# A change to a kernel

A Trainium2 kernel in raw Bass. Each change is traced through the code before it is run; then its result is given, and at the end why.

## The inputs

From the reference program:

~~~python
D_MODEL = 1024
BATCH = 1
SEQ = 256
DEPTH = 2
GRID_W = 64
CTX_LEN = 256
CHUNK = 128
Q_BLOCK = 128
RET_HEADS = 4
RET_DK = 32
RET_DV = 64
GLA_HEADS = 4
GLA_DK = 32
GLA_DV = 64
GLA_LOWRANK = 16
GLA_TAU = 16.0
DIFF_HEADS = 4
DIFF_DH = 64
ROPE_BASE = 10000.0
D_MIX = RET_HEADS * RET_DV + GLA_HEADS * GLA_DV + 2 * DIFF_HEADS * DIFF_DH
IN_WIDTHS = (RET_HEADS * RET_DK, RET_HEADS * RET_DK, RET_HEADS * RET_DV, RET_HEADS * RET_DV,
             GLA_HEADS * GLA_DK, GLA_HEADS * GLA_DK, GLA_HEADS * GLA_DV, GLA_HEADS * GLA_DV, GLA_LOWRANK,
             2 * DIFF_HEADS * DIFF_DH, 2 * DIFF_HEADS * DIFF_DH, 2 * DIFF_HEADS * DIFF_DH)
N_IN = 3088
N_EXPERTS = 64
TOP_K = 6
N_GROUPS = 8
TOPK_GROUPS = 4
D_EXPERT = 256
D_SHARED = 256
ROUTED_SCALE = 2.5
MOE_BLOCK = 128
EPS = 1e-6
kernel_name = 'hybrid_ret_gla_diffattn_moe_dit_block'
_drawn_inputs = setup_inputs
def setup_inputs(seed: int = 0) -> dict:
    key = jax.random.key(seed)
    ks = jax.random.split(key, 32)
    f32 = jnp.float32
    L, D = DEPTH, D_MODEL
    nrm = lambda k, shape, s: jax.random.normal(k, shape, f32) * s
    gamma = 1.0 - 2.0 ** (-5.0 - jnp.arange(RET_HEADS, dtype=f32))
    ret_logit0 = jnp.log(gamma) - jnp.log1p(-gamma)
    return {
        'x': nrm(ks[0], (BATCH, SEQ, D), 1.0),
        'c': nrm(ks[1], (BATCH, D), 1.0),
        'ctx': nrm(ks[2], (BATCH, CTX_LEN, D), 1.0),
        'c_ctx': nrm(ks[3], (D,), 1.0),
        'w_mod': nrm(ks[4], (L, D, 6 * D), 0.5 * D ** -0.5),
        'b_mod': nrm(ks[5], (L, 6 * D), 0.01),
        'g_pre_mix': 1.0 + nrm(ks[6], (L, D), 0.05),
        'g_post_mix': 1.0 + nrm(ks[7], (L, D), 0.05),
        'g_pre_ffn': 1.0 + nrm(ks[8], (L, D), 0.05),
        'g_post_ffn': 1.0 + nrm(ks[9], (L, D), 0.05),
        'w_in': nrm(ks[10], (L, D, N_IN), D ** -0.5),
        'w_out': nrm(ks[11], (L, D_MIX, D), D_MIX ** -0.5),
        'ret_decay_logit': ret_logit0[None, None, :] + nrm(ks[12], (L, 2, RET_HEADS), 0.1),
        'gla_w_gate': nrm(ks[13], (L, 2, GLA_LOWRANK, GLA_HEADS * GLA_DK), GLA_LOWRANK ** -0.5),
        'gla_b_gate': nrm(ks[14], (L, 2, GLA_HEADS * GLA_DK), 0.1),
        'gla_norm_g': 1.0 + nrm(ks[15], (L, GLA_DV), 0.05),
        'diff_lambda': nrm(ks[16], (L, 4, DIFF_DH), 0.1),
        'diff_norm_g': 1.0 + nrm(ks[17], (L, 2 * DIFF_DH), 0.05),
        'w_router': nrm(ks[18], (L, D, N_EXPERTS), D ** -0.5),
        'router_bias': nrm(ks[19], (L, N_EXPERTS), 0.01),
        'w_exp_gate': nrm(ks[20], (L, N_EXPERTS, D, D_EXPERT), D ** -0.5),
        'w_exp_up': nrm(ks[21], (L, N_EXPERTS, D, D_EXPERT), D ** -0.5),
        'w_exp_down': nrm(ks[22], (L, N_EXPERTS, D_EXPERT, D), D_EXPERT ** -0.5),
        'w_sh_gate': nrm(ks[23], (L, D, D_SHARED), D ** -0.5),
        'w_sh_up': nrm(ks[24], (L, D, D_SHARED), D ** -0.5),
        'w_sh_down': nrm(ks[25], (L, D_SHARED, D), D_SHARED ** -0.5),
    }
def setup_inputs(seed=0):
    import zlib
    import numpy as np
    out = dict(_drawn_inputs(seed))
    spreads = {}
    factors = {}
    for name, (base, spread) in spreads.items():
        noise = np.random.default_rng([zlib.crc32(name.encode()), seed]).standard_normal(out[name].shape)
        drawn = base * np.exp(spread * noise) if base else spread * noise
        out[name] = __import__('jax').numpy.asarray(drawn.astype(out[name].dtype))
    for name, factor in factors.items():
        out[name] = (out[name] * factor).astype(out[name].dtype)
    return out
~~~

## The kernel

This version passes the check below. Parts that the changes do not touch are left out, as marked.

~~~python
import math
from contextlib import ExitStack
import numpy as np
import concourse.bass as bass
from concourse import mybir
D = 1024
P = 128
KO = D // P
DEPTH = 2
SEQ = 256
CTX = 256
TOK = SEQ + CTX
TILES = TOK // P
# ... lines 14 to 20 left out
LOWRANK = 16
SLOTS = 64
SLOTW = 3 * KO * DE
NSLOT = 4
# ... lines 25 to 31 left out
IN_LOADS = ((0, 768), (768, 768), (1536, 528), (2064, 512), (2576, 512))
# ... lines 33 to 45 left out
        quarter, half = dh // 4, dh // 2
        dd = i % dh
        which, w = dd // half, dd % half
# ... lines 49 to 88 left out
COFF, _at = {}, 0
for _k, _v in CONSTS.items():
    COFF[_k] = (_at, _v.shape[1])
    _at += _v.shape[1]
CWIDTH = _at
def hybrid_block(nc, x, c, ctx, c_ctx, w_mod, b_mod, g_pre_mix, g_post_mix, g_pre_ffn, g_post_ffn,
# ... lines 95 to 101 left out
    def sem(name):
        if name not in sems:
            sems[name] = stack.enter_context(nc.semaphore(name))
        return sems[name]
    def sb(name, width, dt=f32, parts=P):
        return stack.enter_context(nc.sbuf_tensor(name, [parts, width], dt))
    def nt_of(l):
        return TILES if l < DEPTH - 1 else 2
    with stack:
# ... lines 111 to 113 left out
        qkreg = sb("qkreg", SLOTW)
        vreg = sb("vreg", SLOTW)
        areg = sb("areg", SLOTW)
        tmp = sb("tmp", 4096)
# ... lines 118 to 123 left out
        glag = sb("glag", DEPTH * 64)
        diffg = sb("diffg", DEPTH * 128)
# ... lines 126 to 132 left out
        st = sb("st", 384)
        glrT = areg[0:LOWRANK + 1, 6144 - TOK:6144]
# ... lines 135 to 143 left out
        eps = sb("eps", 1)
# ... lines 145 to 148 left out
        ident = const("ident")
        h2d = [nc.dram_tensor(f"h2_rows{l}", (nt_of(l) * P, D), f32).ap() for l in range(DEPTH)]
        yd = [nc.dram_tensor(f"expert_rows{l}", ((NE + extra_blocks(nt_of(l) * P)) * SLOTS, D), f32).ap()
              for l in range(DEPTH)]
        xgb = [hreg[:, i * D:(i + 1) * D] for i in range(2)]
        xTb = [hreg[:, (2 + i) * D:(3 + i) * D] for i in range(2)]
        yb = [tmp[:, i * 512:(i + 1) * 512] for i in range(NSLOT)]
        silub, hidb, hidTb = ([tmp[:, at + i * P:at + (i + 1) * P] for i in range(2)] for at in (2048, 2304, 2560))
        NBACK = 8
        backb = [(vreg[:, i * D:(i + 1) * D] if i < 6 else qkreg[:, (i - 4) * D:(i - 3) * D]) for i in range(NBACK)]
        Xt = X[:, :].rearrange("p (t d) -> p t d", t=TILES)
        hT = hreg[:, :].rearrange("p (k t) -> p k t", k=KO)
        mix = hreg[:, :].rearrange("p (t d) -> p t d", t=TILES)
        mixT = areg[:, 0:TILES * D].rearrange("p (k t) -> p k t", k=KO)
        slot = [wreg[:, 0:SLOTW], wreg[:, SLOTW:2 * SLOTW], qkreg[:, :], vreg[:, :]]
        qk = qkreg[:, :].rearrange("p (n t) -> p n t", t=TOK)
        RQ, RK, GQ, GK, DQ, DK = 0, 1, 2, 3, 4, 8
        vv = vreg[:, :].rearrange("p (n t w) -> p n t w", n=3, w=512)
        bc = qkreg[:, :].rearrange("p (v s d) -> p v s d", v=3, d=D)
        vec = vecs[:, :].rearrange("p (l n k) -> p l n k", l=DEPTH, k=KO)
        mods = modc[:, :].rearrange("p (l j k s) -> p l j k s", l=DEPTH, j=6, s=2)
        modb = [tmp[:, 3072 + i * P:3072 + (i + 1) * P] for i in range(2)]
        SH1, SC1, GT1, SH2, SC2, GT2 = range(6)
# ... lines 172 to 189 left out
        def bank_of(pe, key, pool="g"):
            b = pools[pool][turn[pool] % len(pools[pool])]
            turn[pool] += 1
            where[key] = (b, uses[b])
            if uses[b]:
                pe.wait_ge(free[b], uses[b])
            uses[b] += 1
            return bank[b]
        def done(ins, key):
            ins.then_inc(full[where[key][0]], 1)
        def product(eng, key):
            b, n = where[key]
            eng.wait_ge(full[b], n + 1)
            return bank[b]
        def release(ins, key):
            ins.then_inc(free[where[key][0]], 1)
        def taken(eng, key):
            b, n = where[key]
            eng.wait_ge(free[b], n + 1)
        def ge(eng, s, v):
            if not (isinstance(v, int) and v <= 0):
                eng.wait_ge(s, v)
        class Chain:
            def __init__(self, eng, name):
                self.eng, self.s, self.n = eng, sem(name), 0
            def __call__(self, ins):
                self.n += 1
                ins.then_inc(self.s, 1)
                self.eng.wait_ge(self.s, self.n)
# ... lines 219 to 221 left out
            def wait(self):
                if self.n:
                    self.eng.wait_ge(self.s, self.n)
        BOOT_LOADS = 26
        def boot(eng):
            eng.wait_ge(sem("boot_loaded"), 16 * BOOT_LOADS)
        def static_loads(l):
            return [("mod", n, i) for n in ([0] if l == 0 else []) for i in range(12)] + \
# ... lines 230 to 247 stand in the diff
            return (0, 1) if l < DEPTH - 1 else (0,)
        def x_ready(eng, l, t):
            if l == 0:
                boot(eng)
            else:
                eng.wait_ge(sem(f"x_done{l - 1}"), t + 1)
        @block.tensor
        def _(pe):
            mm, tr = nc.tensor.matmul, nc.tensor.transpose
            pe.wait_ge(sem("cond_done"), 1)
            for l in range(DEPTH):
                nt = nt_of(l)
                ntok = nt * P
                mcol = mods[:, l]
# ... lines 262 to 278 left out
                if l == 0:
                    for i in range(12):
                        mod_rows(0, 0, i)
                        if i == 0:
                            boot(pe)
# ... lines 284 to 300 stand in the diff
                        last = mm(b[0:n, 0:cols], w[:, k, col:col + n], hT[:, k, 0:cols], start=(k == 0), stop=(k == KO - 1))
                    done(last, key)
                def project(w, col, t, key, cols=512):
                    b = bank_of(pe, key)
                    for k in range(KO):
# ... lines 306 to 322 stand in the diff
                            rope(RK)
                    elif i == 2:
                        project_T(w, 0, LOWRANK, ("glr", l))
# ... lines 326 to 338 left out
                pe.wait_ge(sem(f"ones_row{l}"), 16)
# ... lines 340 to 446 left out
                def diff_scores(t, h):
                    k0 = 0 if t < 2 else SEQ
                    for m in range(2):
                        b = bank_of(pe, ("ds", l, t, h, m))
# ... lines 451 to 456 stand in the diff
                    if h == 0:
                        bank_of(pe, ("do", l, t), "l")
                    ob = bank[where[("do", l, t)][0]]
# ... lines 460 to 472 left out
                for u, (t, h) in enumerate(units):
# ... lines 474 to 480 left out
                    done(last, ("wt", l, u))
                    if l + 1 < DEPTH and u < 12:
# ... lines 483 to 499 stand in the diff
                        for i in range(4):
                            last = mm(b[:, i * P:(i + 1) * P], mcol[:, j, half * 4 + i, s:s + 1].to_broadcast([P, P]),
                                      ident, start=True, stop=True)
                        done(last, key + (half,))
# ... lines 504 to 512 stand in the diff
                    for half in range(2):
                        b = bank_of(pe, ("t3", l, t, half))
                        hv = tmp[:, (t % 2) * D:(t % 2 + 1) * D].rearrange("p (n k) -> p n k", k=KO)
                        for i in range(4):
# ... lines 517 to 528 stand in the diff
                    taken(pe, ("t3", l, t, 0))
                    taken(pe, ("t3", l, t, 1))
# ... lines 531 to 649 left out
        def _(sp):
# ... lines 651 to 655 left out
            sp.dma_start(cr[:, 0, :], c[0].rearrange("(p k) -> p k", k=KO)).then_inc(sem("cond_loaded"), 16)
            sp.dma_start(cr[:, 1, :], c_ctx.rearrange("(p k) -> p k", k=KO)).then_inc(sem("cond_loaded"), 16)
            def boot_loads():
# ... lines 659 to 673 left out
                    load(retl[:, l * 8:(l + 1) * 8], ret_decay_logit[l].rearrange("a b -> (a b)").partition_broadcast(P))
                load(hreg[:, 0:len(LEVELS) * P], level_masks)
# ... lines 676 to 689 stand in the diff
                    elif kind == "in":
                        col, width = IN_LOADS[i]
                        sp.dma_start(to[:, 0:KO * width].rearrange("p (k n) -> p k n", k=KO),
                                     w_in[l].rearrange("(p k) n -> p k n", k=KO)[:, :, col:col + width]).then_inc(s, 16)
# ... lines 694 to 696 left out
                    else:
                        for dst, src in ((to[:, 0:2048], w_sh_gate[l].rearrange("(p k) n -> p (k n)", k=KO)),
# ... lines 699 to 705 stand in the diff
                        sp.dma_start(slot[j][:, at:at + 2048], w[l, bass.ds(e, 1)].rearrange("o (p k) n -> p (o k n)", k=KO))\
                            .then_inc(sem(f"we{l}_{j}_loaded"), 16)
                    sp.dma_start(slot[j][:, 4096:6144].rearrange("p (m n) -> p m n", m=2), w_exp_down[l, bass.ds(e, 1)].rearrange("o (m p) n -> p (o m) n", m=2))\
                        .then_inc(sem(f"we{l}_{j}_loaded"), 16)
                product(sp, ("m", l, 1, nt - 1))
                expert(0, 0)
                sp.wait_ge(sem(f"h2_{l}"), nt)
# ... lines 713 to 717 left out
                with sp.Fori(1, HAND) as g:
                    for j in range(NSLOT):
                        sp.wait_ge(sem(f"down{l}"), (g - 1) * NSLOT + j + 1)
                        expert(g * NSLOT + j, j)
                sp.wait_ge(sem(f"routed{l}"), 1)
# ... lines 723 to 732 left out
            sp.wait_ge(sem("stored"), 32)
        @block.scalar
        def _(act):
            A = nc.scalar.activation
            chain = Chain(act, "act_chain")
# ... lines 738 to 744 left out
            A(lamt[:, 4:8], lamt[:, 0:4], ACT.Exp).then_inc(sem("boot_exps"), 1)
            act.wait_ge(sem("boot_ready"), 1)
            for l in range(DEPTH):
# ... lines 748 to 750 left out
                def copy(out_, in_, key, scale=1.0, func=ACT.Copy):
                    release(A(out_, in_, func, scale=scale), key)
                def root_mean_square(src, junk, s, name):
# ... lines 754 to 769 stand in the diff
                        b = product(act, key)
# ... lines 771 to 789 stand in the diff
                for n in range(4):
# ... lines 791 to 803 stand in the diff
                for v in list(range(NL)) + ["x"]:
                    n = NL if v == "x" else v
# ... lines 806 to 814 left out
                for h in range(4):
# ... lines 816 to 822 left out
                    A(E4[:, 3, :], dist, ACT.Exp, scale=nlb, bias=c256b).then_inc(sem(f"ret_E{l}"), 1)
# ... lines 824 to 826 left out
                def exps(u):
# ... lines 828 to 831 left out
                    for m in range(2):
                        key = ("ds", l, t, h, m)
                        act.wait_ge(sem(f"diff_max{l}"), u + 1)
                        last = A(tmp[:, (u % 2) * 1024 + m * 512:(u % 2) * 1024 + m * 512 + nk], product(act, key)[:, 0:nk],
                                 ACT.Exp, scale=DIFF_SCALE, bias=st[:, 64 + 8 * u + m:65 + 8 * u + m],
                                 accum_out=st[:, 66 + 8 * u + m:67 + 8 * u + m])
# ... lines 838 to 843 stand in the diff
                        exps(u + 1)
                    nk = TOK if t < 2 else CTX
                    key = ("wt", l, u)
                    b = product(act, key)
                    if u >= 2:
                        if units[u - 2][1] == 3:
                            product(act, ("do", l, units[u - 2][0]))
# ... lines 851 to 878 stand in the diff
                        copy(dst.rearrange("p (n k) -> p k n", k=KO)[:, half * 4:half * 4 + 4, :],
                             product(act, k)[:, :].rearrange("p (k n) -> p k n", k=4), k)
# ... lines 881 to 885 left out
                for v, j in enumerate((GT1, SC2, SH2)):
# ... lines 887 to 892 stand in the diff
                    taken(act, ("m", l, 0, t))
# ... lines 894 to 916 left out
                def gate(b, j):
                    act.wait_ge(sem(f"gate_up{l}"), b + 1)
                    ge(act, sem(f"hidden{l}"), b - 1)
                    A(silub[j % 2], bank[2 + j % 2][:, 0:P], ACT.Silu).then_inc(sem(f"gated{l}"), 1)
                def store(b, j):
                    ge(act, sem(f"y_out{l}"), b + 1)
                    for half in range(2):
                        act.dma_start(yd[l][bass.ds(b * SLOTS, SLOTS), half * 512:(half + 1) * 512],
                                      yb[j][half * SLOTS:(half + 1) * SLOTS, :]).then_inc(sem(f"y_stored{l}_{j}"), 16)
# ... lines 926 to 937 left out
                store(ng * NSLOT - 1, NSLOT - 1)
# ... lines 939 to 947 stand in the diff
            TT, TS, STT = V.tensor_tensor, V.tensor_scalar, V.scalar_tensor_tensor
            link = Chain(dve, "dve_chain")
            def total(out_, in_):
                return V.tensor_reduce(out_, in_, AX.X, ALU.add)
            V.memset(cond[:, :], 0.0).then_inc(sem("cond_padded"), 1)
            V.memset(eps[:, :], EPS)
            V.memset(areg[:, 0:512], 0.0).then_inc(sem("zeroed"), 1)
# ... lines 955 to 961 left out
            total(lamt[:, 0:4], prod4).then_inc(sem("boot_sums"), 1)
# ... lines 963 to 965 left out
            lnz = small[:, 0:16].rearrange("p (l a h) -> p l a h", l=DEPTH, a=2)
# ... lines 967 to 975 left out
            V.tensor_copy(lamt[:, 12:13], lamt[:, 8:9]).then_inc(sem("boot_ready"), 1)
            for l in range(DEPTH):
                nt = nt_of(l)
# ... lines 979 to 985 stand in the diff
                        product(dve, ("t1", l, t - 2, 1))
                    TS(tmp[:, (t % 2) * D:(t % 2 + 1) * D], Xt[:, t, :], st[:, 32 + t:33 + t], None, ALU.mult)\
                        .then_inc(sem(f"xn1_{l}"), 1)
# ... lines 989 to 1002 left out
                def mod_gains(n):
                    for i in range(12):
                        taken(dve, ("modt", n, i))
                    for j, g in ((SC1, 0), (GT1, 1), (SC2, 2), (GT2, 3)):
# ... lines 1007 to 1023 stand in the diff
                    part = tmp[:, 2048 + 256 * (i % 2):2304 + 256 * (i % 2)]
                    c_, s_ = (const("cos_r"), const("sin_r")) if n < 4 else (const("cos_d"), const("sin_d"))
                    release(TT(part, b[:, 0:SEQ], s_, ALU.mult), key)
                    link(TT(qk[:, n, 0:SEQ], qk[:, n, 0:SEQ], c_, ALU.mult))
                    taken(dve, key)
# ... lines 1029 to 1037 stand in the diff
                for h in range(4):
                    key = ("gs", l, "d", h)
# ... lines 1040 to 1088 left out
                for h in range(4):
# ... lines 1090 to 1098 left out
                    V.tensor_copy(lamt[:, 13:14], lamt[:, 8:9]).then_inc(sem(f"ret_D{l}"), 1)
# ... lines 1100 to 1109 left out
                def maxima(u):
# ... lines 1111 to 1113 left out
                    for m in range(2):
                        b = product(dve, ("ds", l, t, h, m))
# ... lines 1116 to 1121 stand in the diff
                        maxima(u + 1)
                    if l + 1 < DEPTH and 1 <= u <= 12:
# ... lines 1124 to 1131 left out
                    link(TS(st[:, o + 7:o + 8], st[:, o + 7:o + 8], lamt[:, 8 + l:9 + l], None, ALU.mult))
                    p0 = tmp[:, (u % 2) * 1024:(u % 2) * 1024 + nk]
# ... lines 1134 to 1162 stand in the diff
                        taken(dve, ("bc", l, j, s, 1))
                for t in range(nt):
# ... lines 1165 to 1168 left out
                    TT(Xt[:, t, :], Xt[:, t, :], mix[:, t, :], ALU.add).then_inc(sem(f"x_mid{l}"), 1)
# ... lines 1170 to 1176 left out
                    TT(h2, h2, bc[:, 2, s, :], ALU.add).then_inc(sem(f"h2_{l}"), 1)
# ... lines 1178 to 1310 left out
                def hidden_T(b, j):
                    ge(dve, sem(f"hidT{l}"), b + 1)
                    ge(dve, sem(f"down{l}"), b - 1)
                    V.tensor_copy(hidTb[j % 2], bank[4 + j % 2][:, 0:P]).then_inc(sem(f"hidT_copied{l}"), 1)
                def y_out(b, g, j):
                    ge(dve, sem(f"down{l}"), b + 1)
                    ge(dve, sem(f"y_stored{l}_{j}"), g * 32)
                    V.tensor_copy(yb[j], bank[6 + j % 2][:, :]).then_inc(sem(f"y_out{l}"), 1)
# ... lines 1319 to 1330 left out
                group(0)
                with dve.Fori(1, ng) as g:
# ... lines 1333 to 1338 stand in the diff
                    for k in range(TOPK):
                        i = t * TOPK + k
                        dve.wait_ge(sem(f"back{l}_{i % NBACK}"), 16 * (i // NBACK + 1))
# ... lines 1342 to 1357 stand in the diff
            pool.wait_ge(sem("zeroed"), 1)
            pool.wait_ge(sem("modded0"), 1)
            for l in range(DEPTH):
                n = extra_blocks(nt_of(l) * P) * SLOTS // P
                pool.dma_start(yd[l][NE * SLOTS:, :].rearrange("(p n) (h a) -> p (n h) a", p=P, h=2),
                               areg[:, 0:512].unsqueeze(1).to_broadcast([P, 2 * n, 512])).then_inc(sem("cleared"), 16)
# ... lines 1364 to 1417 left out
~~~

## The check

Each version is built for the chip and then run in the instruction-level simulator with its race detector on. The run must end, and the outputs must be finite and agree with the reference within bounds. A version can fail by a data race, a semaphore race, a deadlock, NaN or inf, wrong values, a read of memory that it has not written, or a refusal by the build. The simulator fills memory that was never written with NaN and refuses most reads of bytes that still belong to an earlier tile.

## Change 1, to the kernel above

~~~diff
--- before.py
+++ after.py
@@ -230,18 +230,28 @@
                 [("in", l, i) for i in range(len(IN_LOADS))] + \
                 [("mod", n, i) for n in range(l + 1, min(l + 2, DEPTH)) for i in range(12)] + \
                 [("out", l, 0), ("out", l, 1), ("sh", l, 0)]
+        def placed(l):
+            held, out_ = {}, []
+            for m, item in enumerate(static_loads(l)):
+                s = item[2] % NSLOT if item[:2] == ("mod", 0) else m % 2
+                out_.append((item, s, held.get(s)))
+                held[s] = item
+            return out_
         def loaded(eng, l, item):
-            loads = static_loads(l)
-            n = loads.index(item)
-            dmas = sum(3 if loads[m][0] == "sh" else 1 for m in range(n % 2, n + 1, 2))
-            eng.wait_ge(sem(f"w{l}_{n % 2}_loaded"), 16 * dmas)
-            return slot[n % 2]
+            dmas = 0
+            place = {i: s for i, s, _ in placed(l)}
+            for i, s, _ in placed(l):
+                dmas += (3 if i[0] == "sh" else 1) * (s == place[item])
+                if i == item:
+                    break
+            eng.wait_ge(sem(f"w{l}_{s}_loaded"), 16 * dmas)
+            return slot[s]
         def last_use(item):
             kind, l, i = item
             if kind == "mod":
                 return "modp", l, i
             if kind == "in":
-                return (("v", l, 0, 3), ("v", l, 1, 3), ("qk", l, DQ + 3), ("qk", l, DK + 3), ("v", l, 2, 3))[i]
+                return (("qk", l, RK), ("v", l, 1, 3), ("qk", l, DQ + 3), ("qk", l, DK + 3), ("v", l, 2, 3))[i]
             return "m", l, i, nt_of(l) - 1
         block = stack.enter_context(nc.Block())
         def streams(l):
@@ -284,17 +294,6 @@
                         else:
                             mod_turned(0, i - 1)
                     mod_turned(0, 11)
-                for t in range(TILES):
-                    pe.wait_ge(sem(f"xn1_{l}"), t + 1)
-                    for half in range(2):
-                        b = bank_of(pe, ("t1", l, t, half))
-                        xn = tmp[:, (t % 2) * D:(t % 2 + 1) * D].rearrange("p (n k) -> p n k", k=KO)
-                        for i in range(4):
-                            last = tr(b[:, i * P:(i + 1) * P], xn[:, :, half * 4 + i], ident)
-                        done(last, ("t1", l, t, half))
-                for t in range(TILES):
-                    taken(pe, ("t1", l, t, 0))
-                    taken(pe, ("t1", l, t, 1))
                 def project_T(w, col, n, key, cols=TOK):
                     b = bank_of(pe, key)
                     for k in range(KO):
@@ -306,17 +305,33 @@
                         last = mm(b[:, 0:cols], hT[:, k, t * P:(t + 1) * P], w[:, k, col:col + cols],
                                   start=(k == 0), stop=(k == KO - 1))
                     done(last, key)
+                w_first = loaded(pe, l, ("in", l, 0))[:, 0:KO * IN_LOADS[0][1]].rearrange("p (k n) -> p k n", k=KO)
+                def first_values(t):
+                    taken(pe, ("t1", l, t, 0))
+                    taken(pe, ("t1", l, t, 1))
+                    project(w_first, 2 * P, t, ("v", l, 0, t), 512 if t < nt else 256)
+                for t in range(TILES):
+                    pe.wait_ge(sem(f"xn1_{l}"), t + 1)
+                    for half in range(2):
+                        b = bank_of(pe, ("t1", l, t, half))
+                        xn = tmp[:, (t % 2) * D:(t % 2 + 1) * D].rearrange("p (n k) -> p n k", k=KO)
+                        for i in range(4):
+                            last = tr(b[:, i * P:(i + 1) * P], xn[:, :, half * 4 + i], ident)
+                        done(last, ("t1", l, t, half))
+                    if t:
+                        first_values(t - 1)
+                first_values(TILES - 1)
                 def rope(n):
                     taken(pe, ("qk", l, n))
                     b = bank_of(pe, ("rope", l, n))
                     done(mm(b[:, 0:SEQ], const("perm_r" if n < 4 else "perm_d"), qk[:, n, 0:SEQ],
                             start=True, stop=True), ("rope", l, n))
                 for i, (_, width) in enumerate(IN_LOADS):
-                    w = loaded(pe, l, ("in", l, i))[:, 0:KO * width].rearrange("p (k n) -> p k n", k=KO)
+                    w = (loaded(pe, l, ("in", l, i)) if i else slot[0])[:, 0:KO * width].rearrange("p (k n) -> p k n", k=KO)
                     if i < 2:
                         project_T(w, 0, P, ("qk", l, 2 * i), ntok)
                         project_T(w, P, P, ("qk", l, 2 * i + 1))
-                        for t in range(TILES):
+                        for t in range(TILES if i else 0):
                             project(w, 2 * P, t, ("v", l, i, t), 512 if t < nt else 256)
                         if i == 0:
                             rope(RQ)
@@ -451,6 +466,14 @@
                         r = slice(64 * m, 64 * m + 64)
                         done(mm(b[:, 0:TOK - k0], qk[r, DQ + h, t * P:(t + 1) * P], qk[r, DK + h, k0:TOK],
                                 start=True, stop=True), ("ds", l, t, h, m))
+                def mix_T(t):
+                    pe.wait_ge(sem(f"mixed{l}"), t + 1)
+                    for half in range(2):
+                        b = bank_of(pe, ("t2", l, t, half))
+                        mv = mix[:, t, :].rearrange("p (n k) -> p n k", k=KO)
+                        for i in range(4):
+                            last = tr(b[:, i * P:(i + 1) * P], mv[:, :, half * 4 + i], ident)
+                        done(last, ("t2", l, t, half))
                 def diff_out(u):
                     t, h = units[u]
                     kts = (0, 1, 2, 3) if t < 2 else (2, 3)
@@ -483,17 +506,11 @@
                         mod_rows(l, l + 1, u)
                     if l + 1 < DEPTH and 0 < u <= 12:
                         mod_turned(l + 1, u - 1)
+                    if h == 3 and t:
+                        mix_T(t - 1)
                     if u:
                         diff_out(u - 1)
                 diff_out(len(units) - 1)
-                for t in range(nt):
-                    pe.wait_ge(sem(f"mixed{l}"), t + 1)
-                    for half in range(2):
-                        b = bank_of(pe, ("t2", l, t, half))
-                        mv = mix[:, t, :].rearrange("p (n k) -> p n k", k=KO)
-                        for i in range(4):
-                            last = tr(b[:, i * P:(i + 1) * P], mv[:, :, half * 4 + i], ident)
-                        done(last, ("t2", l, t, half))
                 def broadcast(j, s, key):
                     for half in range(2):
                         b = bank_of(pe, key + (half,))
@@ -504,9 +521,6 @@
                 for j in (GT1, SC2, SH2):
                     for s in streams(l):
                         broadcast(j, s, ("bc", l, j, s))
-                for t in range(nt):
-                    taken(pe, ("t2", l, t, 0))
-                    taken(pe, ("t2", l, t, 1))
                 w2 = [loaded(pe, l, ("out", l, half))[:, 0:4096].rearrange("p (k n) -> p k n", k=KO) for half in range(2)]
                 def h2_T(t):
                     pe.wait_ge(sem(f"h2_{l}"), t + 1)
@@ -517,12 +531,16 @@
                             last = tr(b[:, i * P:(i + 1) * P], hv[:, :, half * 4 + i], ident)
                         done(last, ("t3", l, t, half))
                 for t in range(nt):
+                    taken(pe, ("t2", l, t, 0))
+                    taken(pe, ("t2", l, t, 1))
                     for half in range(2):
                         b = bank_of(pe, ("m", l, half, t))
                         for k in range(KO):
                             last = mm(b[:, :], mixT[:, k, t * P:(t + 1) * P], w2[half][:, k, :], start=(k == 0), stop=(k == KO - 1))
                         done(last, ("m", l, half, t))
-                    if t:
+                    if t == 0:
+                        mix_T(nt - 1)
+                    else:
                         h2_T(t - 1)
                 h2_T(nt - 1)
                 for t in range(nt):
@@ -676,14 +694,14 @@
                 assert n[0] == BOOT_LOADS
             for l in range(DEPTH):
                 nt = nt_of(l)
-                loads = static_loads(l)
-                for m, item in enumerate(loads):
-                    if m >= 2:
-                        product(sp, last_use(loads[m - 2]))
+                for m, (item, s_, before) in enumerate(placed(l)):
+                    if before:
+                        product(sp, last_use(before))
                     elif l:
                         sp.wait_ge(sem(f"down{l - 1}"), ng_before * NSLOT)
+                        sp.wait_ge(sem(f"added{l - 1}"), 1 + 7 * m)
                     kind, lw, i = item
-                    to, s = slot[m % 2], sem(f"w{l}_{m % 2}_loaded")
+                    to, s = slot[s_], sem(f"w{l}_{s_}_loaded")
                     if kind == "mod":
                         sp.dma_start(to[:, 0:4096].rearrange("p (k n) -> p k n", k=KO),
                                      w_mod[lw].rearrange("(p k) n -> p k n", k=KO)[:, :, i * 512:(i + 1) * 512]).then_inc(s, 16)
@@ -699,7 +717,7 @@
                                          (to[:, 2048:4096], w_sh_up[l].rearrange("(p k) n -> p (k n)", k=KO)),
                                          (to[:, 4096:6144], w_sh_down[l].rearrange("(p m) n -> p (m n)", m=2))):
                             sp.dma_start(dst, src).then_inc(s, 16)
-                    if l == 0 and m == 1:
+                    if l == 0 and m == 3:
                         boot_loads()
                 def expert(e, j):
                     for at, w in ((0, w_exp_gate), (2048, w_exp_up)):
@@ -754,16 +772,10 @@
                     chain(A(junk, src, ACT.Square, accum_out=st[:, s:s + 1]))
                     A(st[:, s + 1:s + 2], st[:, s:s + 1], ACT.Sqrt, scale=1.0 / D, bias=eps[:, 0:1])\
                         .then_inc(sem(name), 1)
-                for t in range(TILES):
+                def stats(l, t):
                     x_ready(act, l, t)
                     root_mean_square(Xt[:, t, :], tmp[:, 2048:3072], 2 * t, f"rms1_{l}")
-                ones_at = COFF["ones"][0]
-                act.dma_start(glrT[LOWRANK:LOWRANK + 1, :].rearrange("o (n a) -> o n a", a=P),
-                              consts[0:1, ones_at:ones_at + P].unsqueeze(1).to_broadcast([1, TILES, P]))\
-                    .then_inc(sem(f"ones_row{l}"), 16)
-                act.wait_ge(sem(f"modded{l}"), 1)
-                mcol = mods[:, l]
-                for t in range(TILES):
+                def enter(l, t):
                     s = 0 if t < 2 else 1
                     for half in range(2):
                         key = ("t1", l, t, half)
@@ -771,19 +783,37 @@
                         for i in range(4):
                             k = half * 4 + i
                             last = A(hT[:, k, t * P:(t + 1) * P], b[:, i * P:(i + 1) * P], ACT.Identity,
-                                     scale=mcol[:, SC1, k, s:s + 1], bias=mcol[:, SH1, k, s:s + 1])
+                                     scale=mods[:, l, SC1, k, s:s + 1], bias=mods[:, l, SH1, k, s:s + 1])
                         release(last, key)
-                def read_v(i, t):
+                def read_v(l, i, t):
                     key = ("v", l, i, t)
                     b = product(act, key)
-                    if t < nt:
+                    if t < nt_of(l):
                         A(vv[:, i, t, 256:512], b[:, 256:512], ACT.Silu)
                     copy(vv[:, i, t, 0:256], b[:, 0:256], key)
+                def enter_tile(l, t):
+                    enter(l, t)
+                    if t:
+                        read_v(l, 0, t - 1)
+                    if t == TILES - 1:
+                        read_v(l, 0, t)
+                def row_of_ones(l):
+                    ones_at = COFF["ones"][0]
+                    act.dma_start(glrT[LOWRANK:LOWRANK + 1, :].rearrange("o (n a) -> o n a", a=P),
+                                  consts[0:1, ones_at:ones_at + P].unsqueeze(1).to_broadcast([1, TILES, P]))\
+                        .then_inc(sem(f"ones_row{l}"), 16)
+                if l == 0:
+                    for t in range(TILES):
+                        stats(0, t)
+                    row_of_ones(0)
+                    act.wait_ge(sem("modded0"), 1)
+                    for t in range(TILES):
+                        enter_tile(0, t)
                 for i in range(2):
                     copy(qk[:, 2 * i, 0:ntok], product(act, ("qk", l, 2 * i))[:, 0:ntok], ("qk", l, 2 * i), GLA_SCALE if i else 1.0)
                     copy(qk[:, 2 * i + 1, :], product(act, ("qk", l, 2 * i + 1))[:, :], ("qk", l, 2 * i + 1), 1.0 if i else RET_SCALE)
-                    for t in range(TILES):
-                        read_v(i, t)
+                    for t in range(TILES if i else 0):
+                        read_v(l, i, t)
                 copy(glrT[0:LOWRANK, :], product(act, ("glr", l))[0:LOWRANK, :], ("glr", l))
                 for n in range(4):
                     copy(qk[:, DQ + n, 0:ntok], product(act, ("qk", l, DQ + n))[:, 0:ntok], ("qk", l, DQ + n))
@@ -791,13 +821,12 @@
                     copy(qk[:, DK + n, :], product(act, ("qk", l, DK + n))[:, :], ("qk", l, DK + n))
                 for t in range(TILES):
                     copy(vv[:, 2, t, :], product(act, ("v", l, 2, t))[:, :], ("v", l, 2, t))
+                lnz = tmp[:, 1024:2048]
                 for t in range(TILES):
-                    if t >= 2:
-                        taken(act, ("z", l, t - 2))
-                    a = tmp[:, 1024 + (t % 2) * 512:1280 + (t % 2) * 512]
-                    chain(A(a, product(act, ("z", l, t))[:, 0:256], ACT.Abs))
-                    chain(A(a, a, ACT.Exp, scale=-1.0))
-                    A(a, a, ACT.Ln, bias=1.0).then_inc(sem(f"lnz{l}"), 1)
+                    last = A(lnz[:, t * 256:(t + 1) * 256], product(act, ("z", l, t))[:, 0:256], ACT.Abs)
+                chain(last)
+                chain(A(lnz, lnz, ACT.Exp, scale=-1.0))
+                A(lnz, lnz, ACT.Ln, bias=1.0).then_inc(sem(f"lnz{l}"), 1)
                 NL = len(LEVELS) + 1
                 for t in range(TILES):
                     taken(act, ("z", l, t))
@@ -838,6 +867,24 @@
                         release(last, key)
                 def diff_read(t):
                     copy(mix[:, t, 512:1024], product(act, ("do", l, t))[:, :], ("do", l, t))
+                def squares(t):
+                    taken(act, ("og", l, t))
+                    taken(act, ("or", l, t))
+                    taken(act, ("do", l, t))
+                    if t >= 2:
+                        act.wait_ge(sem(f"head_ss{l}"), t - 1)
+                    A(areg[:, 4096 + (t % 2) * D:4096 + (t % 2 + 1) * D], mix[:, t, :], ACT.Square).then_inc(sem(f"head_sq{l}"), 1)
+                def roots(t):
+                    act.wait_ge(sem(f"head_ss{l}"), t + 1)
+                    o = 256 + 32 * t
+                    A(st[:, o + 12:o + 20], st[:, o:o + 8], ACT.Sqrt, scale=1.0 / 64, bias=eps[:, 0:1])
+                    A(st[:, o + 20:o + 24], st[:, o + 8:o + 12], ACT.Sqrt, scale=1.0 / 128, bias=eps[:, 0:1])\
+                        .then_inc(sem(f"head_rms{l}"), 1)
+                def read_mix_T(t):
+                    for half in range(2):
+                        key = ("t2", l, t, half)
+                        copy(mixT[:, half * 4:half * 4 + 4, t * P:(t + 1) * P],
+                             product(act, key)[:, :].rearrange("p (k n) -> p k n", k=4), key)
                 exps(0)
                 for u, (t, h) in enumerate(units):
                     if u + 1 < len(units):
@@ -851,28 +898,17 @@
                         else:
                             act.wait_ge(sem(f"diff_o{l}"), 3 * units[u - 2][0] + units[u - 2][1] + 1)
                     copy(tmp[:, 2048 + (u % 2) * 512:2048 + (u % 2) * 512 + nk], b[:, 0:nk], key)
-                    if u and h == 0:
+                    if t and h == 0:
                         diff_read(t - 1)
+                    if t and h == 1:
+                        squares(t - 1)
+                    if t and h == 2:
+                        roots(t - 1)
+                    if t and h == 3:
+                        read_mix_T(t - 1)
                 diff_read(nt - 1)
-                for t in range(nt):
-                    taken(act, ("og", l, t))
-                    taken(act, ("or", l, t))
-                    taken(act, ("do", l, t))
-                for t in range(nt):
-                    if t >= 2:
-                        act.wait_ge(sem(f"head_ss{l}"), t - 1)
-                    A(tmp[:, (t % 2) * D:(t % 2 + 1) * D], mix[:, t, :], ACT.Square).then_inc(sem(f"head_sq{l}"), 1)
-                for t in range(nt):
-                    act.wait_ge(sem(f"head_ss{l}"), t + 1)
-                    o = 256 + 32 * t
-                    A(st[:, o + 12:o + 20], st[:, o:o + 8], ACT.Sqrt, scale=1.0 / 64, bias=eps[:, 0:1])
-                    A(st[:, o + 20:o + 24], st[:, o + 8:o + 12], ACT.Sqrt, scale=1.0 / 128, bias=eps[:, 0:1])\
-                        .then_inc(sem(f"head_rms{l}"), 1)
-                for t in range(nt):
-                    for half in range(2):
-                        key = ("t2", l, t, half)
-                        copy(mixT[:, half * 4:half * 4 + 4, t * P:(t + 1) * P],
-                             product(act, key)[:, :].rearrange("p (k n) -> p k n", k=4), key)
+                squares(nt - 1)
+                roots(nt - 1)
                 def read_row(dst, key):
                     for half in range(2):
                         k = key + (half,)
@@ -887,6 +923,8 @@
                     for s in streams(l):
                         read_row(bc[:, v, s, :], ("bc", l, j, s))
                 for t in range(nt):
+                    if t == 1:
+                        read_mix_T(nt - 1)
                     for half in range(2):
                         key = ("m", l, half, t)
                         copy(mix[:, t, half * 512:(half + 1) * 512], product(act, key)[:, :], key)
@@ -939,9 +977,15 @@
                 act.wait_ge(sem(f"down{l}"), ng * NSLOT)
                 for s in streams(l):
                     read_row(qkreg[:, s * D:(s + 1) * D], ("bc", l, GT2, s))
+                if l + 1 < DEPTH:
+                    row_of_ones(l + 1)
+                    act.wait_ge(sem(f"modded{l + 1}"), 1)
                 for t in range(nt):
                     act.wait_ge(sem(f"added{l}"), (t + 1) * TOPK)
                     root_mean_square(areg[:, t * D:(t + 1) * D], tmp[:, 2048:3072], 24 + 2 * t, f"rms4_{l}")
+                    if l + 1 < DEPTH:
+                        stats(l + 1, t)
+                        enter_tile(l + 1, t)
         @block.vector
         def _(dve):
             V = nc.vector
@@ -979,7 +1023,7 @@
                 ntok = nt * P
                 nx = extra_blocks(ntok)
                 npr = (NE + nx + NSLOT) // 2
-                def normalised(t):
+                def normalised(l, t):
                     dve.wait_ge(sem(f"rms1_{l}"), t + 1)
                     link(V.reciprocal(st[:, 32 + t:33 + t], st[:, 2 * t + 1:2 * t + 2]))
                     if t >= 2:
@@ -1007,17 +1051,17 @@
                         gain = vec[:, n, g, :].unsqueeze(2).to_broadcast([P, KO, 2])
                         last = STT(mods[:, n, j], mods[:, n, j], 1.0 if j in (SC1, SC2) else 0.0, gain, ALU.add, ALU.mult)
                     last.then_inc(sem(f"modded{n}"), 1)
-                normalised(0)
-                normalised(1)
                 if l == 0:
+                    normalised(0, 0)
+                    normalised(0, 1)
                     for i in range(12):
                         mod_copy(0, i)
                         if i:
                             mod_column(0, i - 1)
                     mod_column(0, 11)
                     mod_gains(0)
-                normalised(2)
-                normalised(3)
+                    normalised(0, 2)
+                    normalised(0, 3)
                 for i, n in enumerate((RQ, RK, 4, 5, 6, 7, 8, 9, 10, 11)):
                     key = ("rope", l, n)
                     b = product(dve, key)
@@ -1029,9 +1073,9 @@
                     TT(qk[:, n, 0:SEQ], qk[:, n, 0:SEQ], part, ALU.add).then_inc(sem(f"roped{l}"), 1)
                 for t in range(TILES):
                     key = ("z", l, t)
-                    dve.wait_ge(sem(f"lnz{l}"), t + 1)
+                    dve.wait_ge(sem(f"lnz{l}"), 1)
                     b = product(dve, key)
-                    a = 1024 + (t % 2) * 512
+                    a = 1024 + t * 256
                     release(STT(la[:, t, :], b[:, 0:256], 0.0, tmp[:, a:a + 256], ALU.min, ALU.subtract), key)
                 if l == 0:
                     dve.wait_ge(sem("cleared"), 16 * DEPTH)
@@ -1116,6 +1160,27 @@
                         last = V.tensor_reduce(st[:, o + 4 + m:o + 5 + m], b[:, 0:nk], AX.X, ALU.max)
                     link(last)
                     TS(st[:, o:o + 2], st[:, o + 4:o + 6], -DIFF_SCALE, None, ALU.mult).then_inc(sem(f"diff_max{l}"), 1)
+                def head_sums(t):
+                    dve.wait_ge(sem(f"head_sq{l}"), t + 1)
+                    sq = areg[:, 4096 + (t % 2) * D:4096 + (t % 2 + 1) * D]
+                    o = 256 + 32 * t
+                    total(st[:, o:o + 8], sq[:, 0:512].rearrange("p (n a) -> p n a", a=64))
+                    total(st[:, o + 8:o + 12], sq[:, 512:1024].rearrange("p (n a) -> p n a", a=128))\
+                        .then_inc(sem(f"head_ss{l}"), 1)
+                def head_norms(t):
+                    o = 256 + 32 * t
+                    dve.wait_ge(sem(f"head_rms{l}"), t + 1)
+                    link(V.reciprocal(st[:, o + 12:o + 24], st[:, o + 12:o + 24]))
+                    m8 = mix[:, t, 0:512].rearrange("p (n a) -> p n a", a=64)
+                    m4 = mix[:, t, 512:1024].rearrange("p (n a) -> p n a", a=128)
+                    TT(m8, m8, st[:, o + 12:o + 20].unsqueeze(2).to_broadcast([P, 8, 64]), ALU.mult)
+                    link(TT(m4, m4, st[:, o + 20:o + 24].unsqueeze(2).to_broadcast([P, 4, 128]), ALU.mult))
+                    TT(mix[:, t, 0:256], mix[:, t, 0:256], vv[:, 0, t, 256:512], ALU.mult)
+                    link(TT(mix[:, t, 256:512], mix[:, t, 256:512], vv[:, 1, t, 256:512], ALU.mult))
+                    g4 = mix[:, t, 256:512].rearrange("p (n a) -> p n a", a=64)
+                    TT(g4, g4, glag[:, l * 64:(l + 1) * 64].unsqueeze(1).to_broadcast([P, 4, 64]), ALU.mult)
+                    TT(m4, m4, diffg[:, l * 128:(l + 1) * 128].unsqueeze(1).to_broadcast([P, 4, 128]), ALU.mult)\
+                        .then_inc(sem(f"mixed{l}"), 1)
                 maxima(0)
                 for u, (t, h) in enumerate(units):
                     if u + 1 < len(units):
@@ -1134,29 +1199,14 @@
                     p1 = tmp[:, (u % 2) * 1024 + 512:(u % 2) * 1024 + 512 + nk]
                     link(TS(p1, p1, st[:, o + 7:o + 8], None, ALU.mult))
                     STT(p0, p0, st[:, o + 6:o + 7], p1, ALU.mult, ALU.add).then_inc(sem(f"diff_w{l}"), 1)
+                    if t and h == 1:
+                        head_sums(t - 1)
+                    if t and h == 2:
+                        head_norms(t - 1)
+                head_sums(nt - 1)
+                head_norms(nt - 1)
                 if l + 1 < DEPTH:
                     mod_gains(l + 1)
-                for t in range(nt):
-                    dve.wait_ge(sem(f"head_sq{l}"), t + 1)
-                    sq = tmp[:, (t % 2) * D:(t % 2 + 1) * D]
-                    o = 256 + 32 * t
-                    total(st[:, o:o + 8], sq[:, 0:512].rearrange("p (n a) -> p n a", a=64))
-                    total(st[:, o + 8:o + 12], sq[:, 512:1024].rearrange("p (n a) -> p n a", a=128))\
-                        .then_inc(sem(f"head_ss{l}"), 1)
-                for t in range(nt):
-                    o = 256 + 32 * t
-                    dve.wait_ge(sem(f"head_rms{l}"), t + 1)
-                    link(V.reciprocal(st[:, o + 12:o + 24], st[:, o + 12:o + 24]))
-                    m8 = mix[:, t, 0:512].rearrange("p (n a) -> p n a", a=64)
-                    m4 = mix[:, t, 512:1024].rearrange("p (n a) -> p n a", a=128)
-                    TT(m8, m8, st[:, o + 12:o + 20].unsqueeze(2).to_broadcast([P, 8, 64]), ALU.mult)
-                    link(TT(m4, m4, st[:, o + 20:o + 24].unsqueeze(2).to_broadcast([P, 4, 128]), ALU.mult))
-                    TT(mix[:, t, 0:256], mix[:, t, 0:256], vv[:, 0, t, 256:512], ALU.mult)
-                    link(TT(mix[:, t, 256:512], mix[:, t, 256:512], vv[:, 1, t, 256:512], ALU.mult))
-                    g4 = mix[:, t, 256:512].rearrange("p (n a) -> p n a", a=64)
-                    TT(g4, g4, glag[:, l * 64:(l + 1) * 64].unsqueeze(1).to_broadcast([P, 4, 64]), ALU.mult)
-                    TT(m4, m4, diffg[:, l * 128:(l + 1) * 128].unsqueeze(1).to_broadcast([P, 4, 128]), ALU.mult)\
-                        .then_inc(sem(f"mixed{l}"), 1)
                 for s in streams(l):
                     for j in (GT1, SC2, SH2):
                         taken(dve, ("bc", l, j, s, 0))
@@ -1333,6 +1383,16 @@
                     group(g)
                 hidden_T(ng * NSLOT - 1, NSLOT - 1)
                 y_out(ng * NSLOT - 1, ng - 1, NSLOT - 1)
+                for s in streams(l):
+                    taken(dve, ("bc", l, GT2, s, 0))
+                    taken(dve, ("bc", l, GT2, s, 1))
+                def residual(t):
+                    s = 0 if t < 2 else 1
+                    dve.wait_ge(sem(f"rms4_{l}"), t + 1)
+                    link(V.reciprocal(st[:, 40 + t:41 + t], st[:, 25 + 2 * t:26 + 2 * t]))
+                    f = areg[:, t * D:(t + 1) * D]
+                    link(STT(f, f, st[:, 40 + t:41 + t], qkreg[:, s * D:(s + 1) * D], ALU.mult, ALU.mult))
+                    TT(Xt[:, t, :], Xt[:, t, :], f, ALU.add).then_inc(sem(f"x_done{l}"), 1)
                 for t in range(nt):
                     taken(dve, ("sd", l, t, 0))
                     taken(dve, ("sd", l, t, 1))
@@ -1342,16 +1402,13 @@
                         f = areg[:, t * D:(t + 1) * D]
                         STT(f, backb[i % NBACK], w6[:, i:i + 1], f, ALU.mult, ALU.add).then_inc(sem(f"added{l}"), 1)
                         dve.wait_ge(sem(f"added{l}"), i + 1)
-                for s in streams(l):
-                    taken(dve, ("bc", l, GT2, s, 0))
-                    taken(dve, ("bc", l, GT2, s, 1))
-                for t in range(nt):
-                    s = 0 if t < 2 else 1
-                    dve.wait_ge(sem(f"rms4_{l}"), t + 1)
-                    link(V.reciprocal(st[:, 40 + t:41 + t], st[:, 25 + 2 * t:26 + 2 * t]))
-                    f = areg[:, t * D:(t + 1) * D]
-                    link(STT(f, f, st[:, 40 + t:41 + t], qkreg[:, s * D:(s + 1) * D], ALU.mult, ALU.mult))
-                    TT(Xt[:, t, :], Xt[:, t, :], f, ALU.add).then_inc(sem(f"x_done{l}"), 1)
+                        if t and k == 1:
+                            residual(t - 1)
+                        if t and k == 3 and l + 1 < DEPTH:
+                            normalised(l + 1, t - 1)
+                residual(nt - 1)
+                if l + 1 < DEPTH:
+                    normalised(l + 1, nt - 1)
         @block.gpsimd
         def _(pool):
             G = nc.gpsimd
~~~

### Trace

**Step 1. The hunks in order.**
- `placed`/`loaded`: layer 0's mod loads rotate over four slots (wreg halves, qkreg, vreg); semaphores `w0_0..3_loaded`. `last_use` of in 0 becomes ("qk", l, RK).
- PE entry: t1 transposes interleave with `first_values` (bank keys ("v", l, 0, t)); the later loop skips i = 0.
- PE attention: `mix_T(t-1)` at h == 3; the last one moves after the first "m" product.
- SP: waits on `before`; for l > 0 a wait on `added{l-1}`; boot loads at m == 3.
- ACT entry: `stats`, `enter`, `enter_tile`, `row_of_ones` become functions, run inline only for l == 0.
- ACT lnz: one batch in tmp[1024:2048], `lnz{l}` reaches 1.
- ACT attention: `squares` into areg[4096:6144], `roots`, `read_mix_T` inside the unit loop.
- ACT tail: after rms4 of tile t, `stats(l+1, t)` and `enter_tile(l+1, t)`.
- DVE: `normalised(l, t)`, `head_sums`, `head_norms`, `residual` interleaved; `normalised(l+1, t-1)` at k == 3.

**Step 2. Four slots for the mod loads.** Layer 0: mods 0..3 go to slots 0..3 with `before` None; mod 4 waits for product ("modp", 0, 0); mod 11 lies in slot 3. In 0 has m = 12, slot 0, before = mod 8; in 1 has slot 1, before = mod 9. `loaded` sums DMAs per slot: mod 8 gives slot 0 a value of 48, in 0 gives 64. Each refill waits for a product of its predecessor, which itself waited for the load, so two DMAs of one slot are never outstanding together. Could vreg still hold mod 11 when `read_v(0, 0, 0)` writes vreg? `act.wait_ge(sem("modded0"), 1)` stands before the entry loop, and `mod_gains` follows all twelve columns. Closed.

**Step 3. Layer 1's first loads.** m = 0 waits `added0` >= 1, m = 1 waits `added0` >= 8; m >= 2 have a `before`. Targets are wreg halves. in 0's last use is RK; the PE runs v for t 0..3 earlier, and matmuls complete in program order, so the RK product covers them. Closed.

**Step 4. Attention interleave: can it lock?** At t = 1, h = 1, the DVE posts diff_w for that unit, then waits `head_sq` 1. ACT copies wt of that unit (PE needs only diff_w) and then runs `squares(0)`. At h = 2, ACT's `roots(0)` waits `head_ss` 1, already posted at h = 1; DVE's `head_norms(0)` waits `head_rms` 1. At h = 3 the PE has finished wt before `mix_T(0)`, and ACT reads t2 after its wt copy. At nt = 2, `mix_T(1)` follows m of tile 0, ACT reads it at t == 1, and the PE's `taken` for tile 1 comes next. No cycle. The areg uses inside the omitted attention lines are not shown, so their overlap with mixT and the squares cannot be judged.

**Step 5. lnz batch.** ACT writes tmp[1024 + 256t] for four tiles, chains, then raises `lnz` once; DVE reads a = 1024 + 256t after waiting 1. Queue order on ACT carries the four Abs writes up to the chained last one. The ranges agree.

**Step 6. Tail pipeline: is there a cycle?** With TOPK = 6 and nt = 4, i runs 0..23. DVE i = 6..11 is tile 1: at i = 7 `residual(0)` waits `rms4_0` >= 1, which ACT gives after `added0` >= 6. At i = 9 `normalised(1, 0)` waits `rms1_1` >= 1; ACT's `stats(1, 0)` waits x_done0 >= 1. PE, already in layer 1, transposes on `xn1_1` >= 1 and ACT enters tile 0. Tile 2, i = 12..17: `residual(1)` at i = 13, `normalised(1, 1)` at i = 15. After i = 23 come the last residual and normalisation. Nothing waits backwards, so it progresses.

**Step 7. What entry of layer 1 overwrites.** Entry formerly began once the gathering was over. `enter` writes hT = hreg, where xgb and xTb lie; ACT has passed `down{l}` = ng*NSLOT, so the expert products are finished with it. `read_v` writes vv. The layout is `vreg ... "p (n t w)"`, n = 3, w = 512: vv[:, 0, t] is vreg[512t : 512t+512], together vreg[0:2048]. And `backb` for index < 6 is vreg[i*D:(i+1)*D]: backb[0] = vreg[0:1024], backb[1] = vreg[1024:2048]. Are those buffers idle when `read_v(1, 0, ·)` runs?

Uses of backb[0] are i = 0, 8, 16; of backb[1], i = 1, 9, 17. Both 16 and 17 belong to tile 2.

ACT at its t = 1: wait `added0` >= 12, rms4, `stats(1, 1)` waits x_done0 >= 2 (posted at i = 13), `enter(1, 1)` waits product ("t1", 1, 1, ·), then `read_v(1, 0, 0)` waits product ("v", 1, 0, 0). PE issues that product after t1 of tile 1, which needs `xn1_1` >= 2, posted by DVE at i = 15, k == 3. Then `first_values(0)` needs ACT's release of t1 of tile 0 and in 0 in slot 0, gated by `added0` >= 1. The largest progress that ACT's write implies is therefore added = 16 (i = 15).

DVE's next instruction is `dve.wait_ge(sem("back0_0"), 48)` and `STT(f, backb[0], ...)` for i = 16, reading vreg[0:1024]. ACT's write of vreg[0:256] and the Silu write of vreg[256:512] have no wait on `added0` >= 17. The gather DMA for i = 16 also writes these bytes; its completion is observed only by DVE's wait at i = 16, after the `xn1_1` post.

**Step 8. Could something printed close it?** `bank_of` on the PE may wait for free banks; earlier users were shared products and the GT2 rows, and the DVE's `taken(dve, ("sd", l, t, 1))` concerns tiles already passed. For tile 2 that wait is before i = 12. SP's `added` gate of 1 + 7 = 8 concerns in 1 and is below 17 anyway. Nothing orders i = 16. The other tiles: `read_v(1, 0, 1)` writes vreg[512:1024] after `xn1_1` >= 3, posted at i = 21, beyond 16; `read_v(1, 0, 2)` and (3) come later still and backb[1]'s last read is i = 17. So only v tile 0 collides, both with the DVE read and with the gather's write.

**Step 9. Other buffers of the tail.** GT2 rows in qkreg[0:2048] are read by residual(3); layer 1's first qk write follows `enter(1, 3)`, which follows x_done0 = 4. backb[6], backb[7] are qkreg[2048:4096], with last uses i = 22, 23, before the last residual. xn goes to tmp[0:2048], the yb buffers; their stores must have landed before the gathers that read yd, whose issuing lines are left out. Glr's ones row goes to areg[5632:6144] on partition 16, outside the f tiles at areg[0:4096].

**Step 10. Weighing.** The unordered pair in vreg[0:512], ACT's `read_v(1, 0, 0)` against DVE's STT of i = 16 and its gather, is absent of any edge on every schedule, so a race detector should report it, before wrong values could be compared. The less certain matter is the hidden areg use in attention, whose failure would also be a race. The forecast is a data race.

Verdict before the run: it fails with a data race (chance of passing: 6 in 100).

### Result

The version failed with a data race.

~~~text
RaceCondition: Single-core race (core 0)
WRITE(vreg) without proper synchronization with prior op READ(vreg) which is DVE instruction #787, but this WRITE is only synchronized with DVE instructions through #786.
Prior Instruction I-7111 : DVE TensorScalarPtr wait:S[back0_0]>=48 out=[dt.float32@areg_set+2048:[[6144, 128], [1, 1024]]] in=[dt.float32@vreg_set:[[6144, 128], [1, 1024]], dt.float32@tmp_set+3976:[[4096, 128], [1, 1]], dt.float32@areg_set+2048:[[6144, 128], [1, 1024]]] op0=AluOpType.mult reverse0=False op1=AluOpType.add reverse1=False apply_transpose=False is_tensor_scalar_addr=False is_scalar_tensor_tensor=True is_tensor_tensor_scan=False negate_second_output=False  update:S[added0]++1
Current Instruction I-5370 : ACT Activation wait:S[bank0_full]>=47 out=[dt.float32@vreg_set+256:[[6144, 128], [1, 256]]] in=[dt.float32@bank0_set+256:[[512, 128], [1, 256]], 0, 1, 0] func=ActivationFunctionType.Silu 
~~~

## Why change 1 failed

Another version passed the same check. Against the failing version:

~~~diff
--- before.py
+++ after.py
@@ -155,7 +155,7 @@
         yb = [tmp[:, i * 512:(i + 1) * 512] for i in range(NSLOT)]
         silub, hidb, hidTb = ([tmp[:, at + i * P:at + (i + 1) * P] for i in range(2)] for at in (2048, 2304, 2560))
         NBACK = 8
-        backb = [(vreg[:, i * D:(i + 1) * D] if i < 6 else qkreg[:, (i - 4) * D:(i - 3) * D]) for i in range(NBACK)]
+        backb = [(vreg if i < 4 else qkreg)[:, (2 + i % 4) * D:(3 + i % 4) * D] for i in range(NBACK)]
         Xt = X[:, :].rearrange("p (t d) -> p t d", t=TILES)
         hT = hreg[:, :].rearrange("p (k t) -> p k t", k=KO)
         mix = hreg[:, :].rearrange("p (t d) -> p t d", t=TILES)
~~~

Layer 0's tail reads gathered expert rows through `backb`, where `backb[0]` was `vreg[:, 0:1024]`, used at i = 0, 8 and 16. The change lets ACT enter layer 1 inside that loop, and `read_v(1, 0, 0)` writes `vv[:, 0, 0, :]`, which is `vreg[:, 0:512]`.

The latest DVE progress behind that write is `xn1_1` at 2, posted by `normalised(1, 1)` at t = 2, k = 3, so after i = 15. The next `STT` is i = 16, with `wait:S[back0_0]>=48`, reading `vreg` [1, 1024]. That is I-7111, DVE instruction #787. I-5370, the Silu write at `vreg_set+256`, is ordered only through #786. The rule comes from the message and the code: a write needs a semaphore path from the earlier read on another engine.

In the kernel before the change, layer 1's `stats`-like loop waited `x_done0` for all four tiles before any entry, which put every gather first.

The new `backb` line moves the buffers to `vreg[:, 2048:6144]` and `qkreg[:, 2048:6144]`. Entry writes only `vreg[:, 0:2048]`, so the overlap is gone: a cure. A chip could be harmed too, since the Trainium skill's overview page calls its engines independent and unsynced access a real hazard: a gathered row or a v tile can be corrupted. Not run.

The trace in hindsight. The forecast was right. Step 7 decided it: i = 16 on `backb[0]` against `read_v(1, 0, 0)`, with progress only to i = 15. The message confirms the pair, including the Silu half and the count 48.

One side claim is false. Step 2: "two DMAs of one slot are never outstanding together"; the "sh" item issues three `sp.dma_start` into one slot with no wait between them, to disjoint columns, which is harmless.

Steps 4 and 10 left the areg use in attention open because its lines are left out. The passing version keeps it unchanged, so the simulator finds no race there. The gather write for i = 16, also named in step 7, goes with the same repair. Step 9's yb doubt rested on left-out issuing lines; the pass settles it for the simulator.

To carry over. When the next layer's entry is moved inside the previous layer's last loop, list every buffer the entry writes and compare the latest loop index its waits imply with the last index that still uses those bytes, including rotating buffers aliased onto the same register.
